# Softmax row sums taken from the weighted-value matmuls through a ones column in the value tile, with the evacuation, normalisation and tail buffers rearranged to match

A Trainium2 kernel in Tile, reviewed for correctness before it was run.

## The reference

~~~python
import jax, jax.numpy as jnp
from jax import lax
import numpy as np
D_MODEL = 1024
BATCH = 1
SEQ = 1024
DEPTH = 1
CHUNK = 64
N_META = 16
Q_BLOCK = 128
EPS = 1e-6
NEG_INF = -1e30
ROPE_BASE = 10000.0
FOX_HEADS = 8
FOX_HEAD_DIM = D_MODEL // (2 * FOX_HEADS)
FOX_WIDTH = FOX_HEADS * FOX_HEAD_DIM
MLA_HEADS = 8
MLA_NOPE_DIM = 64
MLA_ROPE_DIM = 32
MLA_V_DIM = D_MODEL // (2 * MLA_HEADS)
MLA_Q_RANK = D_MODEL // 4
MLA_KV_RANK = D_MODEL // 8
MLA_QK_DIM = MLA_NOPE_DIM + MLA_ROPE_DIM
MLA_WIDTH = MLA_HEADS * MLA_V_DIM
D_MIX = FOX_WIDTH + MLA_WIDTH
IN_SPLITS = (FOX_WIDTH, FOX_WIDTH, FOX_WIDTH, FOX_HEADS, FOX_WIDTH,
             MLA_Q_RANK, MLA_KV_RANK, MLA_ROPE_DIM, MLA_WIDTH)
D_IN = sum(IN_SPLITS)
kernel_name = "hybrid_fox_mla_parallel_heads"
def _rmsnorm(x, g):
    xf = x.astype(jnp.float32)
    r = lax.rsqrt(jnp.mean(xf * xf, axis=-1, keepdims=True) + EPS)
    return (xf * r * g.astype(jnp.float32)).astype(x.dtype)
def _rope(x, cos, sin):
    half = x.shape[-1] // 2
    x1, x2 = x[..., :half], x[..., half:]
    c, s = cos[None, :, None, :], sin[None, :, None, :]
    return jnp.concatenate([x1 * c - x2 * s, x1 * s + x2 * c], axis=-1)
def _chunk_id(p):
    return jnp.where(p < N_META, 0, 1 + (p - N_META) // CHUNK)
def _chunk_end(p):
    if p < N_META:
        return N_META
    return N_META + ((p - N_META) // CHUNK + 1) * CHUNK
def _block_sweep(q, k, v, scale, key_end, mask_and_bias):
    L = q.shape[1]
    outs = []
    for q0 in range(0, L, Q_BLOCK):
        kend = key_end(q0)
        s = jnp.einsum('bqhd,bkhd->bhqk', q[:, q0:q0 + Q_BLOCK], k[:, :kend]).astype(jnp.float32) * scale
        s = mask_and_bias(s, q0, kend)
        p = jax.nn.softmax(s, axis=-1).astype(v.dtype)
        outs.append(jnp.einsum('bhqk,bkhd->bqhd', p, v[:, :kend]))
    return jnp.concatenate(outs, axis=1)
def _layer(x, norm_pre, norm_post, w_in, b_f, q_norm, w_uq, kv_norm, w_ukv, w_out, cos, sin):
    B, L, _ = x.shape
    h = _rmsnorm(x, norm_pre)
    proj = h @ w_in
    (fq, fk, fv, f_logit, f_gate, c_q, c_kv, k_r, m_gate) = jnp.split(
        proj, np.cumsum(IN_SPLITS)[:-1].tolist(), axis=-1)
    fq = fq.reshape(B, L, FOX_HEADS, FOX_HEAD_DIM)
    fk = fk.reshape(B, L, FOX_HEADS, FOX_HEAD_DIM)
    fv = fv.reshape(B, L, FOX_HEADS, FOX_HEAD_DIM)
    log_f = jax.nn.log_sigmoid((f_logit + b_f).astype(jnp.float32))
    cum = jnp.cumsum(log_f, axis=1).transpose(0, 2, 1)
    def fox_mask_bias(s, q0, kend):
        qpos = q0 + jnp.arange(Q_BLOCK)
        kpos = jnp.arange(kend)
        decay = cum[:, :, q0:q0 + Q_BLOCK, None] - cum[:, :, None, :kend]
        return jnp.where(kpos[None, :] <= qpos[:, None], s + decay, NEG_INF)
    fox = _block_sweep(fq, fk, fv, FOX_HEAD_DIM ** -0.5,
                       lambda q0: q0 + Q_BLOCK, fox_mask_bias)
    fox = fox.reshape(B, L, FOX_WIDTH) * jax.nn.silu(f_gate)
    q = (_rmsnorm(c_q, q_norm) @ w_uq).reshape(B, L, MLA_HEADS, MLA_QK_DIM)
    q = jnp.concatenate([q[..., :MLA_NOPE_DIM], _rope(q[..., MLA_NOPE_DIM:], cos, sin)], axis=-1)
    kv = (_rmsnorm(c_kv, kv_norm) @ w_ukv).reshape(B, L, MLA_HEADS, MLA_NOPE_DIM + MLA_V_DIM)
    k_nope, mv = kv[..., :MLA_NOPE_DIM], kv[..., MLA_NOPE_DIM:]
    k_rope = _rope(k_r[:, :, None, :], cos, sin)
    k = jnp.concatenate([k_nope, jnp.broadcast_to(k_rope, (B, L, MLA_HEADS, MLA_ROPE_DIM))], axis=-1)
    def mla_mask(s, q0, kend):
        cq = _chunk_id(q0 + jnp.arange(Q_BLOCK))
        ck = _chunk_id(jnp.arange(kend))
        return jnp.where(ck[None, :] <= cq[:, None], s, NEG_INF)
    mla = _block_sweep(q, k, mv, MLA_QK_DIM ** -0.5,
                       lambda q0: min(L, _chunk_end(q0 + Q_BLOCK - 1)), mla_mask)
    mla = mla.reshape(B, L, MLA_WIDTH) * jax.nn.silu(m_gate)
    y = jnp.concatenate([fox, mla], axis=-1) @ w_out
    return x + _rmsnorm(y, norm_post)
def setup_inputs(seed: int = 0) -> dict:
    key = jax.random.key(seed)
    ks = jax.random.split(key, 14)
    n = jax.random.normal
    f32 = jnp.float32
    return {
        "x": n(ks[0], (BATCH, SEQ, D_MODEL), f32),
        "meta": n(ks[1], (N_META, D_MODEL), f32),
        "norm_pre": 1.0 + 0.05 * n(ks[2], (DEPTH, D_MODEL), f32),
        "norm_post": 1.0 + 0.05 * n(ks[3], (DEPTH, D_MODEL), f32),
        "w_in": n(ks[4], (DEPTH, D_MODEL, D_IN), f32) * D_MODEL ** -0.5,
        "b_f": 2.0 + 0.5 * n(ks[5], (DEPTH, FOX_HEADS), f32),
        "q_norm": 1.0 + 0.05 * n(ks[6], (DEPTH, MLA_Q_RANK), f32),
        "w_uq": n(ks[7], (DEPTH, MLA_Q_RANK, MLA_HEADS * MLA_QK_DIM), f32) * MLA_Q_RANK ** -0.5,
        "kv_norm": 1.0 + 0.05 * n(ks[8], (DEPTH, MLA_KV_RANK), f32),
        "w_ukv": n(ks[9], (DEPTH, MLA_KV_RANK, MLA_HEADS * (MLA_NOPE_DIM + MLA_V_DIM)), f32) * MLA_KV_RANK ** -0.5,
        "w_out": n(ks[10], (DEPTH, D_MIX, D_MODEL), f32) * D_MIX ** -0.5,
    }
def reference(x, meta, norm_pre, norm_post, w_in, b_f, q_norm, w_uq, kv_norm, w_ukv, w_out):
    B, S, D = x.shape
    L = S + N_META
    Lp = ((L + Q_BLOCK - 1) // Q_BLOCK) * Q_BLOCK
    h = jnp.concatenate([
        jnp.broadcast_to(meta.astype(x.dtype)[None], (B, N_META, D)),
        x,
        jnp.zeros((B, Lp - L, D), x.dtype)], axis=1)
    pos = jnp.arange(Lp, dtype=jnp.float32)
    inv_freq = ROPE_BASE ** (-jnp.arange(0, MLA_ROPE_DIM, 2, dtype=jnp.float32) / MLA_ROPE_DIM)
    ang = pos[:, None] * inv_freq[None, :]
    cos, sin = jnp.cos(ang).astype(x.dtype), jnp.sin(ang).astype(x.dtype)
    for l in range(DEPTH):
        h = _layer(h, norm_pre[l], norm_post[l], w_in[l], b_f[l], q_norm[l], w_uq[l],
                   kv_norm[l], w_ukv[l], w_out[l], cos, sin)
    return h[:, N_META:N_META + S]
_drawn_inputs = setup_inputs
def setup_inputs(seed=0):
    import zlib
    import numpy as np
    out = dict(_drawn_inputs(seed))
    spreads = {}
    factors = {'q_norm': 5.054, 'kv_norm': 3.14}
    for name, (base, spread) in spreads.items():
        noise = np.random.default_rng([zlib.crc32(name.encode()), seed]).standard_normal(out[name].shape)
        drawn = base * np.exp(spread * noise) if base else spread * noise
        out[name] = __import__('jax').numpy.asarray(drawn.astype(out[name].dtype))
    for name, factor in factors.items():
        out[name] = (out[name] * factor).astype(out[name].dtype)
    return out
~~~

## The kernel before

This version passed the check below.

Parts that the change does not touch are left out, as marked.

~~~python
import math
from collections import deque
from contextlib import ExitStack
import concourse.bass as bass
import concourse.tile as tile
from concourse import mybir
from concourse._compat import with_exitstack
from concourse.masks import make_identity
F32 = mybir.dt.float32
F32R = mybir.dt.float32r
BF16 = mybir.dt.bfloat16
F16 = mybir.dt.float16
I32 = mybir.dt.int32
AF = mybir.ActivationFunctionType
ALU = mybir.AluOpType
AX = mybir.AxisListType
PSUM = bass.MemoryType.PSUM
DRAM = bass.MemoryType.DRAM
P = 128
D = 1024
S = 1024
NM = 16
L = NM + S
NC = D // P
NT = S // P
H = 8
HD = 64
EPS = 1e-6
MASKED = -(2.0**100)
PSCALE = 32768.0
LN_PSCALE = 15 * math.log(2.0)
TOP = 2.0**-15
CAP = 64.0
NCUM = 3
LATQ, LATK = 8192.0, 2048.0
OUTK = 2.0**-30
CHUNKS = ((0, 346), (346, 346), (692, 348))
XA = NM + S // 2
XCHUNKS = ((0, 264), (264, 264), (XA, 512))
HALVES = ((0, 512), (512, 512))
COL_FQ, COL_FK, COL_FV, COL_F, COL_FG = 0, 512, 1024, 1536, 1544
COL_CQ, COL_CKV, COL_KR, COL_MG = 2056, 2312, 2440, 2472
@with_exitstack
def hybrid_kernel(ctx, tc, x, meta, norm_pre, norm_post, w_in, b_f, q_norm, w_uq, kv_norm, w_ukv, w_out,
# ... lines 45 to 47 left out
    V, A, G, T, SY = nc.vector, nc.scalar, nc.gpsimd, nc.tensor, nc.sync
    def pool(name, bufs=1, space=None, side=None):
# ... lines 50 to 55 left out
        return st.enter_context(tc.tile_pool(name=name, bufs=bufs, **kw)), st
    dram, dram_st = pool("dram", space=DRAM)
    ctx.enter_context(dram_st)
    lat_d = dram.tile([2, 4, P, L], F16, name="lat_d")
    vm_d = dram.tile([H, P, NT + 1, 2, HD], F16, name="vm_d")
    mg_d = dram.tile([4, P, S], F32, name="mg_d")
    cum_d = dram.tile([NCUM, H, L], F16, name="cum_d")
    y_d = dram.tile([6, P, D], F32, name="y_d")
    const, const_st = pool("const")
    ctx.enter_context(const_st)
    ident = const.tile([P, P], F32, name="ident")
    make_identity(nc, ident)
    ident16 = const.tile([P, P], BF16, name="ident16")
    V.tensor_copy(ident16, ident)
    tri = const.tile([P, P], BF16, name="tri")
    G.memset(tri, 0.0)
    G.affine_select(tri, tri, pattern=[[-1, P]], compare_op=ALU.is_ge, fill=MASKED, base=0, channel_multiplier=1)
    blk = const.tile([P, 64], BF16, name="blk")
    G.memset(blk, 0.0)
    G.memset(blk[0:64, :], MASKED)
    ones8f = const.tile([P, 1], F32, name="ones8f")
    G.memset(ones8f, 1.0)
    eps_t = const.tile([P, 1], F32, name="eps_t")
    V.memset(eps_t, EPS)
    tiny = const.tile([P, 1], F32, name="tiny")
    G.memset(tiny, 1e-30)
    ones16 = const.tile([P, P], BF16, name="ones16")
    G.memset(ones16, 1.0)
    inv_f = const.tile([P, 4], F32, name="inv_f")
    inv_m = const.tile([P, 4], F32, name="inv_m")
    inv_g = const.tile([P, 8], F32, name="inv_g")
    col = {}
    def column(name):
        col[name] = t = const.tile([P, 1], F32, name=name)
        return t
    EARLY = 4
    BLOCKS = [("f", 0), ("q", 0), ("q", 1), ("q", 2)] + [("q", h) for h in range(3, H)] + [("f", p) for p in (1, 2, 3)] + [
        ("m", p) for p in range(4)]
    PLACE = {b: k for k, b in enumerate(BLOCKS)}
    NB = len(BLOCKS)
    FOXB = slice(PLACE["q", 0], PLACE["q", H - 1] + 1)
    bsq = const.tile([P, NB], BF16, name="bsq")
    G.memset(bsq, 0.0)
    bsc, bisc, bgt = (const.tile([P, NB], F32, name=n) for n in ("bsc", "bisc", "bgt"))
    gq = const.tile([P, 2], F32, name="gq")
    gkv = const.tile([P, 1], F32, name="gkv")
    bf = const.tile([P, H], F32, name="bf")
    warm = const.tile([P, 1], F32, name="warm")
    A.activation(warm, eps_t, AF.Sqrt)
    V_pool, V_st = pool("vp", side="left")
    ctx.enter_context(V_st)
    Vt = V_pool.tile([P, NT + 1, H + 1, 2, HD], F16, name="Vt")
    xb_pool, xb_st = pool("xb", side="right")
    ctx.enter_context(xb_st)
    xBh = xb_pool.tile([P, NC, S // 2], F16, name="xBh")
    xBl = xb_pool.tile([P, NC, S // 2], F16, name="xBl")
    fw, fw_st = pool("fw", bufs=2, side="right")
    ctx.enter_context(fw_st)
    xa_pool, xat_st = pool("xat", side="right")
    xAh = xa_pool.tile([P, NC, XA], F16, name="xAh")
    xAl = xa_pool.tile([P, NC, XA], F16, name="xAl")
    def xT(lo, c, c0, n):
        t, o = (((xAh, xAl), 0), ((xBh, xBl), XA))[c0 >= XA]
        return t[lo][:, c, c0 - o : c0 - o + n]
    def split(raw, hi, lo, hi_eng, lo_eng):
        if hi_eng is A:
            A.copy(hi, raw)
        else:
            hi_eng.tensor_copy(hi, raw)
        lo_eng.tensor_tensor(lo, raw, hi.bitcast(F32) if hi.dtype == F32R else hi, ALU.subtract)
    def scaled_split(raw, scale, hi, lo):
        A.activation(hi, raw, AF.Copy, scale=scale)
        V.scalar_tensor_tensor(lo, raw, scale, hi, ALU.mult, ALU.subtract)
    def scale_of_squares(total, name, s=None, i=None):
        if s is None:
            s, i = column(name), column("i" + name)
        m = const.tile([P, total.shape[-1]], F32, name="m" + name)
# ... lines 133 to 140 left out
    def rsqrt_mean(pl, ss, tag, eps=eps_t):
        sd, r0, v, r = (pl.tile([P, ss.shape[-1]], F32, name=n, tag=n + tag, bufs=2) for n in ("sd", "r0", "v", "r"))
# ... lines 143 to 160 left out
    xTm = xa.tile([P, NC, P], F16, name="xTm")
    rnat = xa.tile([P, NT + 1, 64], F32, name="rnat")
    fnat = xa.tile([P, NT + 1, H], F32, name="fnat")
    W1 = 424
    w1h = a1.tile([P, NC, W1], F16, name="w1h")
    w1l = a1.tile([P, NC, W1], F16, name="w1l")
    w2h = a2.tile([P, NC, 512], F16, name="w2h")
    w2l = a2.tile([P, NC, 512], F16, name="w2l")
    wv = w_in[0].rearrange("(c p) n -> p c n", p=P)
    gB = xa.tile([P, D], F32, name="gB")
    wkv = w_ukv[0].rearrange("p (h k d) -> p k h d", k=2, d=HD)
    wv_h = xa.tile([P, H, HD], F16, name="wv_h")
    wv_l = xa.tile([P, H, HD], F16, name="wv_l")
    scale_f = xa.tile([P, 512], BF16, name="scale_f")
    scale_m = xa.tile([P, 512], BF16, name="scale_m")
    scale_fu = xa.tile([P, 512], BF16, name="scale_fu")
    scale_mu = xa.tile([P, 512], BF16, name="scale_mu")
    def total_of(sums, name):
        pt = ps_t.tile([P, 1], F32, name=name, tag="pt")
        T.matmul(pt, ones16, sums, start=True, stop=True)
        return pt
    def load_ukv(k):
        raw = fw.tile([P, 2, H, HD], F32, name="wkr", tag="wr", bufs=3)[:, 0]
# ... lines 184 to 187 left out
    def load_x(t):
        if t < 4:
            xt = xs.tile([P, D], F32, name=f"xt{t}", tag="xt", bufs=3)
        else:
            xt = fw.tile([P, D], F32, name=f"xt{t}", tag="wr", bufs=3)
# ... lines 193 to 201 left out
    def load_w(k, cols):
        pl, tag = ((fw, "wr"), (xa, "wr2"))[k % 2]
        raw = pl.tile([P, 2, 512], F32, name="wraw", tag=tag, bufs=3 if k % 2 == 0 else 5)
# ... lines 205 to 214 left out
    s1sq = xa.tile([P, 4], BF16, name="s1sq")
    def square_w1(k):
        junk = xa.tile([P, D], BF16, name="junk1", tag="vs", bufs=2)
        A.activation(junk[:, 0 : 2 * W1], raws[k][:, :, 0:W1], AF.Square, accum_out=s1sq[:, k : k + 1])
    def scale_w1():
        pt = ps_t.tile([P, 4], F32, name="w1sum", tag="pt")
# ... lines 221 to 227 left out
    def square_w2(k):
        for c in range(2 * k, 2 * k + 2):
            sq = xa.tile([P, 512], BF16, name="sq", tag="sq", bufs=2)
# ... lines 231 to 239 left out
    def natural_groups(pss, wh, wl, lo, n, c0=0, c1=NC):
# ... lines 241 to 252 left out
        for t, ps in pss:
            if t == 0:
                low = xa.tile([P, 512], F32, name="low", tag="vs", bufs=2)
                A.copy(low[96:P, 0:n], ps[64:96, lo : lo + n])
                V.tensor_tensor(ps[96:P, lo : lo + n], ps[96:P, lo : lo + n], low[96:P, 0:n], ALU.add)
    def norm(t):
        xt = xts[t]
        junk = xa.tile([P, D], BF16, name="junk", tag="vs", bufs=2)
        ss = xs.tile([P, 1], F32, name="ss", tag="ssx", bufs=2)
        if t == 1:
            s2 = xs.tile([P, 2], F32, name="s2x", tag="s2x", bufs=1)
# ... lines 264 to 269 left out
        rx = xs.tile([P, 1], F32, name="rx", tag="rx", bufs=2)
# ... lines 271 to 273 left out
    def turn(t):
        xt = xts.pop(t)
        for g in range(2):
            pt = ps_t.tile([P, 4, P], F32, name="pt", tag="pt")
# ... lines 278 to 288 left out
    def split_v(src, scale, hi, lo):
        vs = xa.tile([P, H, HD], F32, name="vs", tag="vs", bufs=2)
# ... lines 291 to 293 left out
    def column_scales(ss, n, scale):
        b = xa.tile([P, 512], F32, name="bound", tag="vs", bufs=2)
# ... lines 296 to 300 left out
    def inverse_scales(scale, inv):
        pt = ps_t.tile([P, 4], F32, name="pinv", tag="pt")
# ... lines 303 to 306 left out
    def psa(name):
        psn[0] += 1
        pl, tag = ((ps_a, "psa"), (ps_g, "g"))[psn[0] // 2 % 2]
        return pl.tile([P, 512], F32, name=name, tag=tag)
# ... lines 311 to 315 left out
    def latents_out(t, ps):
        nt = xs.tile([P, 448], F32, name="nt", tag="nt", bufs=2)
        junk = xa.tile([P, D], BF16, name="junk2", tag="vs", bufs=2)
        ss = xs.tile([P, 2], F32, name="ss2", tag="ss2", bufs=2)
# ... lines 320 to 325 left out
        rl = xs.tile([P, 2], F32, name="rl", tag="rl", bufs=2)
# ... lines 327 to 330 left out
        kr = xs.tile([P, 40], F32, name="kr", tag="kr", bufs=2)
        V.tensor_scalar(kr, ps[:, 384:424], col["iu1"], None, ALU.mult)
        t1 = xs.tile([P, 32], F32, name="t1", tag="t1", bufs=2)
        G.tensor_tensor(t1, kr[:, 0:32], rnat[:, t, 0:32], ALU.mult)
        t2 = xs.tile([P, 32], F32, name="t2", tag="t2", bufs=2)
# ... lines 336 to 342 left out
    def latents_T(t):
        nt = nts.pop(t)
        b0 = 2 if t == 0 else 0
        pt = ps_t.tile([P, 4, P], F32, name="pl", tag="pt")
        for b, c0 in ((0, 0), (1, 128), (2, 256), (3, 320)):
            if b >= b0:
                T.transpose(pt[:, b, :], nt[:, c0 : c0 + P], ident)
        lat = xs.tile([P, 2, 4, P], F16, name="lat", tag="lat", bufs=3)
        split(pt[:, b0:, :], lat[:, 0, b0:, :], lat[:, 1, b0:, :], A, V)
        if t == 0:
            for k in range(2):
                SY.dma_start(lat_d[k, 2:4, :, 0:NM].rearrange("b p k -> p b k"), lat[:, k, 2:4, 112:128])
        else:
            SY.dma_start(lat_d[:, :, :, NM + (t - 1) * P : NM + t * P].rearrange("h b p k -> p h b k"), lat)
        lts[t] = lat[:, 0, 2, :], lat[:, 1, 2, :]
    def latents_V(t):
        lh, ll = lts.pop(t)
        pv = psa("pv")
        T.matmul(pv, lh, wv_h.rearrange("p h d -> p (h d)"), start=True, stop=False)
        T.matmul(pv, lh, wv_l.rearrange("p h d -> p (h d)"), start=False, stop=False)
        T.matmul(pv, ll, wv_h.rearrange("p h d -> p (h d)"), start=False, stop=True)
        vm = xs.tile([P, H, 2, HD], F16, name="vm", tag="vm", bufs=1)
        split_v(pv, scale_mu, vm[:, :, 0, :], vm[:, :, 1, :])
        SY.dma_start(vm_d[:, :, t].rearrange("h p k d -> p h k d"), vm)
    def values_out(t, ps):
        split_v(ps, scale_fu, Vt[:, t, 1 : H + 1, 0, :], Vt[:, t, 1 : H + 1, 1, :])
# ... lines 369 to 374 left out
    def load_block(block, staged=False):
        kind, k = block
        segs = {"q": ((COL_FQ + k * HD, HD), (COL_FK + k * HD, HD)), "f": ((COL_FG + k * P, P),), "m": ((COL_MG + k * P, P),)}[kind]
        pl, tag, bufs = (xa, "wr2", 5) if staged else (fw, "wr", 3)
        raw = pl.tile([P, NC, P], F32, name="wr", tag=tag, bufs=bufs)
        o = 0
        for c0, n in segs:
            SY.dma_start(raw[:, :, o : o + n], wv[:, :, c0 : c0 + n], allow_slow_non_contiguous=True)
            o += n
        return raw
    def square_block(block, raw):
        k = PLACE[block]
        junk = xa.tile([P, D], BF16, name="junkb", tag="junkb", bufs=1)
        A.activation(junk, raw.rearrange("p c n -> p (c n)"), AF.Square, accum_out=bsq[:, k : k + 1])
    def scale_blocks(k0, k1):
        pt = ps_t.tile([P, NB], F32, name="bsum", tag="pt")
        T.matmul(pt[:, k0:k1], ones16, bsq[:, k0:k1], start=True, stop=True)
        scale_of_squares(pt[:, k0:k1], f"b{k0}", bsc[:, k0:k1], bisc[:, k0:k1])
    def block_parts(block, raw):
        k = PLACE[block]
        bturn[0] ^= 1
        pair = fw.tile([P, 2, NC, P], F16, name="wp", tag=("wh", "wl")[bturn[0]], bufs=2)
# ... lines 397 to 411 left out
    wuq = xa.tile([P, 2, 768], F32, name="wuq")
# ... lines 413 to 422 left out
    def keep_busy(n):
        pt = ps_t.tile([P, 512], F32, name="pw", tag="pt")
# ... lines 425 to 445 left out
    wsum = ps_t.tile([P, 512], F32, name="wsum", tag="pt")
# ... lines 447 to 478 left out
    usq = xa.tile([P, 512], BF16, name="usq", tag="sq", bufs=2)
    A.activation(usq, wvr.rearrange("p h d -> p (h d)"), AF.Square)
    latents(0)
    usum = ps_t.tile([P, 512], F32, name="usum", tag="pt")
# ... lines 483 to 503 left out
    FN = [P, NT + 1, H]
    lu = const.tile(FN, F32, name="lu")
    for t in range(4, NT + 1):
# ... lines 507 to 531 left out
        if t == 6:
            sums = xa.tile([P, 4], BF16, name="usums")
            for c in range(2):
                junk = xa.tile([P, D], BF16, name="junk3", tag="junkb", bufs=1)
                A.activation(junk[:, 0:768], wuq[:, c], AF.Square, scale=gq[:, c : c + 1], accum_out=sums[:, c : c + 1])
            junk = xa.tile([P, D], BF16, name="junk3", tag="junkb", bufs=1)
            A.activation(junk[:, 0:512], wkr0.rearrange("p h d -> p (h d)"), AF.Square, accum_out=sums[:, 2:3])
        if t == 7:
            pt = ps_t.tile([P, 4], F32, name="uqsum", tag="pt")
            T.matmul(pt[:, 0:3], ones16, sums[:, 0:3], start=True, stop=True)
            tot = const.tile([P, 2], F32, name="uqtot")
# ... lines 543 to 549 left out
    z = xa.tile(FN, F32, name="z")
    V.tensor_tensor(z, fnat, bf.unsqueeze(1).to_broadcast(FN), ALU.add)
    na = xa.tile(FN, F32, name="na")
    V.scalar_tensor_tensor(na, z, -1.0, z, ALU.mult, ALU.min)
    ee = xa.tile(FN, F32, name="ee")
    A.activation(ee, na, AF.Exp)
    uu = xa.tile(FN, F32, name="uu")
# ... lines 557 to 578 left out
    def mla_factors():
# ... lines 580 to 592 left out
        gqs = const.tile([P, 2], F32, name="gqs")
# ... lines 594 to 605 left out
    NBLK = 2 * (NT + 1) + 2
    STEPS = ((7, 0), (6, 1), (5, 2), (4, 3))
    ST = [[stp.tile([P, L], F16, name=f"st{b}{k}") for k in range(4)] for b in range(2)]
# ... lines 609 to 615 left out
    class Operands:
        def __init__(self, kind, load, parts, first=0, loaded=None):
            self.kind, self.load, self.parts, self.first, self.loaded = kind, load, parts, first, loaded
        def start(self):
# ... lines 620 to 638 left out
    def work(head, amount):
        credit[0] += amount
        prepare()
        while jobs and jobs[0][0] <= head and credit[0] > 0.0:
            prepare()
            c = next(jobs[0][2], None)
            if c is None:
                jobs.popleft()
                prepare()
# ... lines 648 to 652 left out
    def evacuate_later(fn):
        evacuate()
        evacs.append(fn)
    def product(name):
        evacuate()
        return ps_g.tile([P, 512], F32, name=name, tag="g")
    avs = ps_o.tile([P, 2, 2, HD], F32, name="avs")
    LAG = 3
    NPH = 3
    phs = [at.tile([P, NBLK * P], F16, name=f"ph{k}", tag=f"ph{k}", bufs=1) for k in range(NPH)]
    for ph in phs:
        G.memset(ph.rearrange("p (b k) -> p b k", k=P)[:, 0 : NT + 3 : NT + 2, 0:96], 0.0)
    WT = 344
    def scores(i, passes, mask, mask_w, s1):
        W = NM + P * (i + 1)
        if i < 3:
            parts = [s1[:, 0:W]]
            pieces = [(parts[0], 0, W)]
        else:
            W2 = W - WT if i == NT - 1 else W
            s2 = ps_s.tile([P, 2, 512], F32, name="s2", tag="s2")
            w0 = W2 // 2
            parts = [s2.rearrange("p a b -> p (a b)")[:, 512 - w0 : 512 - w0 + W2]]
            pieces = [(s2[:, 0, 512 - w0 : 512], 0, w0), (s2[:, 1, 0 : W2 - w0], w0, W2 - w0)]
            if W2 < W:
                parts.append(s1[:, 512 - WT : 512])
                pieces.append((parts[1], W2, WT))
        for pi, (o, k0, w) in enumerate(pieces):
            last = pi == len(pieces) - 1
            for q, (sta, mov) in enumerate(passes):
                T.matmul(o, sta[:, i * P : (i + 1) * P], mov[:, k0 : k0 + w],
                         start=q == 0, stop=q == len(passes) - 1 and not last)
            if last:
                T.matmul(o[:, w - mask_w : w], ident16, mask, start=False, stop=True)
        return parts
    def peaks(parts_a, parts_b, inv):
        nb = at.tile([P, 3], F32, name="nb", tag="nb", bufs=4)
        for k, part in zip((0, 2), parts_a):
            V.tensor_reduce(nb[:, k : k + 1], part, AX.X, ALU.max, negate=True)
        V.tensor_reduce(nb[:, 1:2], parts_b[0], AX.X, ALU.max, negate=True)
        if len(parts_a) == 2:
            V.tensor_tensor(nb[:, 0:1], nb[:, 0:1], nb[:, 2:3], ALU.min)
        nbs = at.tile([P, 2], F32, name="nbs", tag="nbs", bufs=4)
        V.tensor_scalar(nbs, nb[:, 0:2], inv, LN_PSCALE, ALU.mult, ALU.add)
        return nbs[:, 0:1], nbs[:, 1:2]
    def exponentials(i, parts, nb, inv, pr, sums):
        c0 = 0
        for part, c in zip(parts, (i, NT)):
            c1 = c0 + part.shape[-1]
            A.activation(pr[:, c0:c1], part, AF.Exp, bias=nb, scale=inv, accum_out=sums[:, c : c + 1])
            c0 = c1
    B0 = NT + 2
    def high(i, pr, ph):
        W = NM + P * (i + 1)
        if i == 0:
            V.tensor_copy(ph[:, 112 : 112 + W], pr)
        else:
            A.copy(ph[:, 112 : 112 + W], pr)
    def low(i, pr, ph, lo):
        W = NM + P * (i + 1)
        V.tensor_tensor(lo, pr[:, NM:W], ph[:, P : P + W - NM], ALU.subtract)
    def weighted(av, i, hi, lo, vh):
        n = i + 1
        avf = av.rearrange("p t d -> p (t d)")
        for j in range(n + 1):
            if j > 0:
                T.matmul(avf[:, 0:HD], lo[:, j - 1, :], Vt[:, j, vh, 0], start=False, stop=False)
            T.matmul(avf, hi[:, j, :], Vt[:, j, vh].rearrange("p t d -> p (t d)"), start=j == 0, stop=j == n)
    def head_end(onat, hh, sums):
        V.tensor_tensor(sums[:, NT - 1 : NT], sums[:, NT - 1 : NT], sums[:, NT : NT + 1], ALU.add)
        rs = at.tile([P, NT], F32, name="rs", tag="rs", bufs=2)
        V.reciprocal(rs, sums[:, 0:NT])
        o = onat[:, :, hh * HD : (hh + 1) * HD]
        G.tensor_tensor(o, o, rs.unsqueeze(2).to_broadcast([P, NT, HD]), ALU.mult)
# ... lines 727 to 730 left out
    ogF = gp.tile([P, 4, 2, S], F16, name="ogF")
    wo1 = gp.tile([P, 4, 2, D], F16, name="wo1")
    def og_part(p, k):
        return ogF[:, p, k, :] if p < 4 else (xBh, xBl)[k].rearrange("p c n -> p (c n)")[:, (p - 4) * S : (p - 3) * S]
    def pair_end(onat, pr_i):
        def half(z):
            ps = product("pso")
            for k in range(4):
                T.transpose(ps[:, k * P : (k + 1) * P], onat[:, 4 * z + k, :], ident)
            og = at.tile([P, 512], F32, name="og", tag="og", bufs=2)
            V.scalar_tensor_tensor(og, ps, OUTK, gates[pr_i, z], ALU.mult, ALU.mult)
            split(og, *(og_part(pr_i, k)[:, z * 512 : (z + 1) * 512] for k in range(2)), A, G)
        for z in range(2):
            extras[now[0] + 1 + z] = lambda z=z: half(z)
    def extra():
        fn = extras.pop(now[0], None)
        if fn is not None:
            fn()
    steps = {}
    def step(first):
        now[0] += 1
        n = now[0]
        if first is not None:
            (ia, ib), passes, mask, mask_w, inv, sums = first[0:6]
            s1 = ps_1.tile([P, 512], F32, name="s1", tag="s1") if ib < 3 else None
            sc = [scores(i, passes, mask, mask_w, s1) for i in (ia, ib)]
            nbs = peaks(*sc, inv)
            wa, wb = NM + P * (ia + 1), NM + P * (ib + 1)
            pr = at.tile([P, wa + wb], F32, name="pr", tag="pr", bufs=2)
            prs = pr[:, 0:wa], pr[:, wa : wa + wb]
            for i, x, nb, p in reversed(list(zip((ia, ib), sc, nbs, prs))):
                exponentials(i, x, nb, inv, p, sums)
            ph = phs[n % NPH]
            la, lb = (B0 + ib + 2) * P, (ia + 2) * P
            los = ph[:, la : la + (ia + 1) * P], ph[:, lb : lb + (ib + 1) * P]
            steps[n] = dict(t=(ia, ib), pr=prs, prw=pr, ph=ph, phs=(ph, ph[:, B0 * P :]), los=los, rest=first[6:])
        evacuate()
        prev = steps.get(n - 1)
        if prev is not None:
            for i, p, h, l in zip(prev["t"], prev["pr"], prev["phs"], prev["los"]):
                low(i, p, h, l)
            ph, n1 = prev["ph"].rearrange("p (b k) -> p b k", k=P), prev["prw"].rearrange("p (b k) -> p b k", k=NM)
            w0 = 1 + 8 * (prev["t"][0] + 1)
            G.tensor_tensor(ph[:, 0 : B0 + 1 : B0, 96:112], n1[:, 0 : w0 + 1 : w0, :],
                            ph[:, 0 : B0 + 1 : B0, 112:128], ALU.subtract)
            prev["pT"] = at.tile([P, NBLK * P], F16, name="pT", tag="pT", bufs=3).rearrange("p (b k) -> p b k", k=P)
            SY.dma_start_transpose(prev["pT"], prev["ph"])
        if first is not None:
            for i, p, h in zip((ia, ib), prs, steps[n]["phs"]):
                high(i, p, h)
        for fn in agenda.pop(n, ()):
            fn()
        old = steps.pop(n - LAG, None)
        if old is not None:
            (ia, ib), pT = old["t"], old["pT"]
            vh, onat, hh, after = old["rest"]
            weighted(avs[:, 1], ia, pT, pT[:, B0 + ib + 2 :, :], vh)
            weighted(avs[:, 0], ib, pT[:, B0:, :], pT[:, ia + 2 :, :], vh)
            V.tensor_reduce(onat[:, ib : ia + 1 : ia - ib, hh * HD : (hh + 1) * HD], avs.rearrange("p i t d -> p i d t"),
                            AX.X, ALU.add)
            if after is not None:
                after(ia, ib)
    def run_head(head, vh, hh, passes, mask, mask_w, inv, onat, after, each=None):
        sums = at.tile([P, NT + 1], F32, name="sums", tag="sums", bufs=2)
        def end(ia, ib):
            head_end(onat, hh, sums)
            if after is not None:
                after()
        ends = [None] * (len(STEPS) - 1) + [end]
        if each is not None:
            ends = [lambda ia, ib: each(ia, ib, sums)] * len(STEPS)
        total = sum(j[1] for j in jobs if j[0] == head)
        for k, tiles in enumerate(STEPS):
            step((tiles, passes, mask, mask_w, inv, sums, vh, onat, hh, ends[k]))
            work(head, 0.6 * total / len(STEPS))
            extra()
            work(head, 0.4 * total / len(STEPS))
        credit[0] = 1e9
        work(head, 0.0)
# ... lines 810 to 812 left out
    def load_w(block, w):
        if block in early:
            w[:] = early.pop(block)
            return None
        st = []
        return Operands("w", lambda: st.append(load_block(block)), lambda: w.__setitem__(slice(None), block_parts(block, st[0])))
    def chan_group(ps, w, c0, n):
        hi, lo = w
        for c in range(NC):
            T.matmul(ps[:, 0:n], hi[:, c, :], xT(0, c, c0, n), start=c == 0, stop=False)
            T.matmul(ps[:, 0:n], hi[:, c, :], xT(1, c, c0, n), start=False, stop=False)
            T.matmul(ps[:, 0:n], lo[:, c, :], xT(0, c, c0, n), start=False, stop=c == NC - 1)
            if c in (1, 3, 5):
                yield n / 400.0
    def decays():
        ident8, ones8 = ident[0:H, 0:H], ones16[0:H, :]
        ncum = fw.tile([P, L], F32, name="ncum", tag="wr", bufs=3)[0:H]
        s1 = ps_1.tile([P, 512], F32, name="pf1", tag="s1")
        T.transpose(s1[0:H, 0:P], lu[:, 0, :], ident)
        V.tensor_tensor_scan(ncum[:, 0:NM], ones8f[0:H].to_broadcast([H, NM]), s1[0:H, 112:128], 0.0, ALU.mult, ALU.subtract)
        pf = ps_s.tile([P, 2, 512], F32, name="pf", tag="s2")
# ... lines 834 to 837 left out
        cmh = const.tile([P, 2], F32, name="cmh")[0:H]
        V.tensor_scalar(cmh[:, 0:1], ncum[:, L - 1 : L], 2.0**-20, None, ALU.max)
        V.tensor_scalar(cmh[:, 0:1].bitcast(I32), cmh[:, 0:1].bitcast(I32), 0x7F800000, None, ALU.bitwise_and)
        dg = const.tile([P, H], BF16, name="dg")[0:H]
        V.tensor_scalar(dg, ident8, cmh[:, 0:1], None, ALU.mult)
        cm = ps_s.tile([P, 2, 512], F32, name="cm", tag="s2")[:, 0, 0:H]
        T.matmul(cm, ones8, dg, start=True, stop=True)
        e = const.tile([P, 5, H], F32, name="fe")
# ... lines 846 to 857 left out
        cparts = [at.tile([P, NBLK * P], F16, name=f"cp{k}", tag="pT", bufs=3)[0:H, 0:L] for k in range(NCUM)]
# ... lines 859 to 867 left out
    fox_c, fox_qc, fox_inv = (const.tile([P, H], F32, name=n) for n in ("fox_c", "fox_qc", "fox_inv"))
    lp, lp_st = pool("lp", side="left")
    ck = [lp.tile([P, L], F16, name=f"ck{k}") for k in range(2)]
    rq_t = lp.tile([P, S], F32, name="rq_t")
    wk_h = lp.tile([P, H, HD], F16, name="wk_h")
    wk_l = lp.tile([P, H, HD], F16, name="wk_l")
# ... lines 874 to 907 left out
    def gate_job(kind, p4, zs):
# ... lines 909 to 911 left out
        def gen():
            for z in zs:
                ps = product("psg")
                yield from chan_group(ps, w, NM + 512 * z, 512)
                e = at.tile([P, 512], F32, name="ge", tag="ge", bufs=1)
                A.activation(e, ps, AF.Tanh, scale=bgt[:, k : k + 1])
                if kind == "f":
                    def evac(e=e, ps=ps, z=z):
                        gates[p4, z] = g = at.tile([P, 512], F32, name="gate", tag="gate", bufs=4)
# ... lines 921 to 928 left out
    GATES = ((("f", 0, (0, 1)),), (("m", 0, (0,)), ("m", 1, (0,))), (("f", 1, (0, 1)),), (("m", 2, (0,)), ("m", 3, (0,))), (("f", 2, (0,)), ("f", 2, (1,))), (("m", 0, (1,)),), (("f", 3, (0, 1)),))
# ... lines 930 to 939 left out
    wo_sq = const.tile([P, 16], BF16, name="wo_sq")
    wo_s, wo_inv = (const.tile([P, 3], F32, name=f"wo_{n}") for n in "si")
    wo_f = const.tile([P, 3, 4], F32, name="wo_f")
    def load_wo(half, z, raws, pl=None):
        for k in range(2):
            raw = (gp if pl is None else pl).tile([P, 2, 512], F32, name="wor", tag="wor" if pl is None else "wr", bufs=2 if pl is None else 3)
            SY.dma_start(raw, wo_v[:, 4 * half + 2 * k : 4 * half + 2 * k + 2, z * 512 : (z + 1) * 512], allow_slow_non_contiguous=True)
            raws.append(raw)
    def square_wo(half, z, raws, k0, k1):
        for c in range(4):
            junk = at.tile([P, 512], BF16, name="junkw", tag="junkw", bufs=1)
# ... lines 951 to 978 left out
    def mla_q(h):
        QH, QL = ST[h % 2][0:2]
        w = []
        def load():
            raw = mp.tile([P, 2, P], F32, name="wqr", tag="wqr", bufs=1)
# ... lines 984 to 987 left out
        def parts():
            raw = w[0]
            hi = mp.tile([P, 2, P], F16, name="wqh", tag="wqh", bufs=2)
            lo = mp.tile([P, 2, P], F16, name="wql", tag="wql", bufs=2)
# ... lines 992 to 996 left out
        def gen(c0, n):
# ... lines 998 to 1003 left out
            def evac():
                qt = mp.tile([P, 512], F32, name="qt", tag="qt", bufs=2)
# ... lines 1006 to 1011 left out
    def mla_k(pair):
        def gen(c0, n):
# ... lines 1014 to 1027 left out
            yield 0.8
        return [(0.8, gen(c0, n), None) for c0, n in CHUNKS]
    ism, cmk, rqs, gqs, gkvs = mla_factors()
    wkr = []
    def load_wk():
        wkr.append(at.tile([P, 512], F32, name="wkr", tag="og", bufs=2).rearrange("p (h d) -> p h d", d=HD))
# ... lines 1034 to 1039 left out
    def load_values(h):
        SY.dma_start(Vt[:, :, h], vm_d[h])
    later(3, lambda: load_values(0))
    for h in range(H - 1):
        pr_i, hh = divmod(h, 2)
        later(len(STEPS) + LAG + 1, lambda h=h: load_values(h + 1))
        if h == H - 3:
            for k in range(2):
                later(1 + k, lambda k=k: load_latent(ck[k], k, 2))
            later(3, load_wk)
            later(4, split_wk)
        if hh == 0:
            onat = at.tile([P, NT, P], F32, name="onat", tag="onat", bufs=2)
# ... lines 1053 to 1063 left out
    cqh = mp.tile([P, 2, S], F16, name="cqh")
    cql = mp.tile([P, 2, S], F16, name="cql")
    KS3 = [(ST[0][2], ST[0][3]), (mp.tile([P, L], F16, name="kh2"), mp.tile([P, L], F16, name="kl2")),
           (ST[1][2], ST[1][3])]
    KSET = (0, 1, 2, 0, 1, 2, 1, 0)
    def out_group(ps, t, z, c0, c1, first, last, n0=0, n=512):
        for c in range(c0, c1):
            hi, lo = (og_part(c, k)[:, t * P : (t + 1) * P] for k in range(2))
# ... lines 1072 to 1076 left out
    NE = 4
    def early_out(t, z):
        def gen():
            ps = product("psy")
            out_group(ps, t, z, 0, NE, 0, NE - 1)
            if t >= 6:
                if z == 0:
                    late[t] = fin.tile([P, D], F32, name=f"late{t}")
                A.activation(late[t][:, z * 512 : (z + 1) * 512], ps, AF.Copy, scale=wo_inv[:, z : z + 1])
            else:
                ys = at.tile([P, 512], F32, name="ys", tag="ys", bufs=1)
# ... lines 1088 to 1101 left out
    for s in range(2):
        later(3 + s, lambda s=s: load_rope(s))
    q1 = mla_q(1)
    for j in in_turn("qqg", q=q1, g=[gate_job("m", p, (1,)) for p in (3,)]):
        add_job(H, *j)
    ojobs = deque((t, z) for t in range(NT) for z in range(2))
    NJOBS = (0, 0, 3, 2, 3, 2, 2, 4)
    for h in range(1, H):
# ... lines 1110 to 1115 left out
    QS, KS, Q2, K2 = ST[1]
    run_head(H - 1, H, 1, ((QS, KS), (Q2, K2)), tri, P, fox_inv[:, H - 1 : H], onat, lambda o=onat: pair_end(o, 3))
    load_rope(2)
    chains = deque()
    ended = []
    def tiles_end(ia, ib, sums):
        if ia == NT - 1:
            V.tensor_tensor(sums[:, ia : ia + 1], sums[:, ia : ia + 1], sums[:, NT : NT + 1], ALU.add)
        both = slice(ib, ia + 1, ia - ib)
        rs = at.tile([P, 2], F32, name="rs2", tag="rs2", bufs=2)
        V.reciprocal(rs, sums[:, both])
        o = onat[:, both, HD:P]
        V.tensor_tensor(o, o, rs.unsqueeze(2).to_broadcast([P, 2, HD]), ALU.mult)
        ended.append(sums)
        def chain():
            ps = ps_1.tile([P, 512], F32, name="pso", tag="s1")
            og = at.tile([P, 512], F32, name="og", tag="og", bufs=2)
            for k, t in enumerate((ib, ia)):
                c = slice(k * P, (k + 1) * P)
                T.transpose(ps[:, c], onat[:, t, :], ident)
                V.scalar_tensor_tensor(og[:, c], ps[:, c], OUTK, gates[7, t // 4][:, t % 4 * P : (t % 4 + 1) * P],
                                       ALU.mult, ALU.mult)
            hi, lo = (og_part(7, k).rearrange("p (t k) -> p t k", k=P)[:, both, :] for k in range(2))
            split(og[:, 0 : 2 * P].rearrange("p (t k) -> p t k", k=P), hi, lo, A, V)
        chains.append(chain)
    for h in range(H):
        p4, hh = divmod(h, 2)
        if hh == 0:
            onat = at.tile([P, NT, P], F32, name="onatm", tag="onat", bufs=2)
        else:
            def load_gate(p4=p4):
                for z in range(2):
                    gates[4 + p4, z] = g = at.tile([P, 512], F32, name="gatem", tag="gate", bufs=4)
                    SY.dma_start(g, mg_d[p4][:, z * 512 : (z + 1) * 512])
            later(2, load_gate)
        if h == H - 2:
            raws2 = {z: [] for z in range(2)}
            later(1, lambda: load_wo(1, 0, raws2[0]))
            later(2, lambda: load_wo(1, 1, raws2[1], fw))
            later(4, lambda: square_wo(1, 0, raws2[0], 0, 8))
        if h == H - 1:
            lp_st.close()
            mp_st.close()
            fin, fin_st = pool("fin", side="right")
            ctx.enter_context(fin_st)
            wo2 = fin.tile([P, 4, 2, D], F16, name="wo2")
            later(1, lambda: square_wo(1, 1, raws2[1], 4, 8))
            later(2, lambda: scale_wo(1, 0, 8))
            for z in range(2):
                for k in range(2):
                    later(2 + z, lambda z=z, k=k: parts_wo(1, z, k, raws2[z], wo2))
        QH, QL = ST[h % 2][0:2]
        KH, KL = KS3[KSET[h]]
        last = (lambda o=onat, p=4 + p4: pair_end(o, p)) if hh else None
        run_head(H + h, h, hh, ((QH, KH), (QL, KH), (QH, KL)), blk, 64, ism, onat, last, tiles_end if h == H - 1 else None)
    tl, tl_st = pool("tl", side="left")
    ctx.enter_context(tl_st)
    gpost = fin.tile([P, D], F32, name="gpost")
    SY.dma_start(gpost, norm_post[0:1, :].to_broadcast([P, D]))
    rows = {}
    slots = deque([(None, "row", 1), (at, "onat", 2)] + [(at, "pr", 2)] * 2 + [(at, f"ph{k}", 1) for k in range(NPH)]
                  + [(at, "pT", 3)] * 3 + [(at, "onat", 2), (None, "row", 1)] + [(at, "pr", 2)] * 2 + [(at, f"ph{k}", 1) for k in range(NPH)])
    def row(name):
        pl, tag, bufs = slots.popleft()
        if pl is None:
            return fin.tile([P, D], F32, name=name, tag="row", bufs=1)
        w = {"onat": D, "pr": 2 * NM + 9 * P}.get(tag, NBLK * P // 2)
        return pl.tile([P, w], F32, name=name, tag=tag, bufs=bufs)[:, 0:D]
    def load_rows(t):
        if t < 6:
            y1 = row("y1")
            SY.dma_start(y1, y_d[t])
        else:
            y1 = late[t]
        xr = row("xr")
        SY.dma_start(xr, x[0, t * P : (t + 1) * P, :])
        rows[t] = y1, xr
    def load_late(t):
        if t == order[-1]:
            pss[t] = None, [(ps_g.tile([P, 512], F32, name="psf", tag="g"), 0, 512),
                            (ps_g.tile([P, 512], F32, name="psf", tag="g")[:, 0:256], 512, 256),
                            (ps_1.tile([P, 512], F32, name="psf", tag="s1")[:, 0:256], 768, 256)]
        else:
            ps = ps_s.tile([P, 2, 512], F32, name="psf", tag="s2")
            pss[t] = ps.rearrange("p a b -> p (a b)"), [(ps[:, 0, :], 0, 512), (ps[:, 1, :], 512, 512)]
    def products(t, c0, c1):
        for ps, n0, n in pss[t][1]:
            out_group(ps, t, n0 // 512, max(c0, NE), c1, NE, 7, n0 % 512, n)
    def final(t):
# ... lines 1205 to 1207 left out
        ss = tl.tile([P, 4], F32, name="ssm", tag="ssm", bufs=2)
        junk = at.tile([P, D], BF16, name="junkm", tag="ge", bufs=1)
        end = t in order[-2:]
        yg = row("yg") if end else y1
        for k, (ps, n0, n) in enumerate(pieces):
# ... lines 1213 to 1217 left out
            if k == 1:
                V.scalar_tensor_tensor(ss[:, 3:4], ss[:, 0:1], EPS, ss[:, 1:2], ALU.add, ALU.add)
        if whole is not None:
            r = rsqrt_mean(tl, ss[:, 0:1], "y")
        else:
            r = rsqrt_mean(tl, ss[:, 2:3], "y", ss[:, 3:4])
        for n0, n in HALVES if whole is None else ((0, D),):
            sl = slice(n0, n0 + n)
            if end:
                V.scalar_tensor_tensor(y1[:, sl], yg[:, sl], r, xr[:, sl], ALU.mult, ALU.add)
            else:
                V.scalar_tensor_tensor(y1, y1, r, gpost, ALU.mult, ALU.mult)
                G.tensor_tensor(y1, y1, xr, ALU.add)
            SY.dma_start(out[0, t * P : (t + 1) * P, sl], y1[:, sl])
    pss = {}
    order = [t for pair in STEPS for t in pair]
    for t in order[:2]:
        load_late(t)
    step(None)
    for t in order[:3]:
        load_rows(t)
    chains.popleft()()
    products(order[0], 0, 7)
    step(None)
    A.activation(warm, ended[0][:, 3:4], AF.Sqrt)
    chains.popleft()()
    for k, t in enumerate(order):
        products(t, 0 if k else 7, 8)
        final(t)
# ... lines 1247 to 1250 left out
        if k == 1:
            step(None)
        if k in (1, 3):
            chains.popleft()()
_INS = ['x', 'meta', 'norm_pre', 'norm_post', 'w_in', 'b_f', 'q_norm', 'w_uq', 'kv_norm', 'w_ukv', 'w_out']
def _rope_tables():
    import numpy as np
    pos = np.arange(L, dtype=np.float32)
    inv = (10000.0 ** (-np.arange(0, 32, 2, dtype=np.float64) / 32.0)).astype(np.float32)
    ang = (pos[:, None] * inv[None, :]).astype(np.float64)
    c, s = np.cos(ang).astype(np.float32), np.sin(ang).astype(np.float32)
# ... lines 1262 to 1269 left out
def kernel(**inputs):
# ... lines 1271 to 1276 left out
    for name, a in [(n, inputs[n]) for n in _INS] + [("rope_nat", nat), ("rope_q", q)]:
        a = _np.ascontiguousarray(a)
        arrays[f"in_{name}"] = a
        args.append(nc.dram_tensor(f"in_{name}", a.shape, mybir.dt.from_np(a.dtype), kind="ExternalInput").ap())
    o = nc.dram_tensor("out_0", (1, S, D), F32, kind="ExternalOutput").ap()
# ... lines 1282 to 1286 left out
~~~

## The change

The value tile gains a column of ones beside each head's high half, so the matmuls that form the weighted values also produce the softmax denominator in a 65th PSUM column. The low half of the values accumulates into the same 64 columns, so one ScalarE copy replaces the VectorE reduction, and the exponentials no longer need an accumulator output. Each head is normalised from a staging tile `ona` into `onat`. In the tail, row buffers move from the `fin` pool to the idle `wh` slots, and the square-root table is warmed right after the last exponentials.

~~~diff
--- before.py
+++ after.py
@@ -103,9 +103,10 @@
     warm = const.tile([P, 1], F32, name="warm")
     A.activation(warm, eps_t, AF.Sqrt)
     V_pool, V_st = pool("vp", side="left")
     ctx.enter_context(V_st)
-    Vt = V_pool.tile([P, NT + 1, H + 1, 2, HD], F16, name="Vt")
+    Vt = V_pool.tile([P, NT + 1, H + 1, 2 * HD + 2], F16, name="Vt")
+    G.memset(Vt[:, :, :, 2 * HD :], 1.0)
     xb_pool, xb_st = pool("xb", side="right")
     ctx.enter_context(xb_st)
     xBh = xb_pool.tile([P, NC, S // 2], F16, name="xBh")
     xBl = xb_pool.tile([P, NC, S // 2], F16, name="xBl")
@@ -361,12 +362,12 @@
         T.matmul(pv, lh, wv_h.rearrange("p h d -> p (h d)"), start=True, stop=False)
         T.matmul(pv, lh, wv_l.rearrange("p h d -> p (h d)"), start=False, stop=False)
         T.matmul(pv, ll, wv_h.rearrange("p h d -> p (h d)"), start=False, stop=True)
         vm = xs.tile([P, H, 2, HD], F16, name="vm", tag="vm", bufs=1)
-        split_v(pv, scale_mu, vm[:, :, 0, :], vm[:, :, 1, :])
+        split_v(pv, scale_mu, vm[:, :, 1, :], vm[:, :, 0, :])
         SY.dma_start(vm_d[:, :, t].rearrange("h p k d -> p h k d"), vm)
     def values_out(t, ps):
-        split_v(ps, scale_fu, Vt[:, t, 1 : H + 1, 0, :], Vt[:, t, 1 : H + 1, 1, :])
+        split_v(ps, scale_fu, Vt[:, t, 1 : H + 1, HD : 2 * HD], Vt[:, t, 1 : H + 1, 0:HD])
     def values(t):
         ps = psa("ps2")
         natural_groups([(t, ps)], w2h, w2l, 0, 512)
         values_out(t, ps)
@@ -655,9 +656,9 @@
         evacs.append(fn)
     def product(name):
         evacuate()
         return ps_g.tile([P, 512], F32, name=name, tag="g")
-    avs = ps_o.tile([P, 2, 2, HD], F32, name="avs")
+    avs = ps_o.tile([P, 2, HD + 1], F32, name="avs")
     LAG = 3
     NPH = 3
     phs = [at.tile([P, NBLK * P], F16, name=f"ph{k}", tag=f"ph{k}", bufs=1) for k in range(NPH)]
     for ph in phs:
@@ -694,13 +695,13 @@
             V.tensor_tensor(nb[:, 0:1], nb[:, 0:1], nb[:, 2:3], ALU.min)
         nbs = at.tile([P, 2], F32, name="nbs", tag="nbs", bufs=4)
         V.tensor_scalar(nbs, nb[:, 0:2], inv, LN_PSCALE, ALU.mult, ALU.add)
         return nbs[:, 0:1], nbs[:, 1:2]
-    def exponentials(i, parts, nb, inv, pr, sums):
+    def exponentials(parts, nb, inv, pr):
         c0 = 0
-        for part, c in zip(parts, (i, NT)):
+        for part in parts:
             c1 = c0 + part.shape[-1]
-            A.activation(pr[:, c0:c1], part, AF.Exp, bias=nb, scale=inv, accum_out=sums[:, c : c + 1])
+            A.activation(pr[:, c0:c1], part, AF.Exp, bias=nb, scale=inv)
             c0 = c1
     B0 = NT + 2
     def high(i, pr, ph):
         W = NM + P * (i + 1)
@@ -712,19 +713,18 @@
         W = NM + P * (i + 1)
         V.tensor_tensor(lo, pr[:, NM:W], ph[:, P : P + W - NM], ALU.subtract)
     def weighted(av, i, hi, lo, vh):
         n = i + 1
-        avf = av.rearrange("p t d -> p (t d)")
         for j in range(n + 1):
+            vl, v1 = Vt[:, j, vh, 0:HD], Vt[:, j, vh, HD : 2 * HD + 1]
+            T.matmul(av, hi[:, j, :], v1, start=j == 0, stop=False)
             if j > 0:
-                T.matmul(avf[:, 0:HD], lo[:, j - 1, :], Vt[:, j, vh, 0], start=False, stop=False)
-            T.matmul(avf, hi[:, j, :], Vt[:, j, vh].rearrange("p t d -> p (t d)"), start=j == 0, stop=j == n)
-    def head_end(onat, hh, sums):
-        V.tensor_tensor(sums[:, NT - 1 : NT], sums[:, NT - 1 : NT], sums[:, NT : NT + 1], ALU.add)
+                T.matmul(av, lo[:, j - 1, :], v1, start=False, stop=False)
+            T.matmul(av[:, 0:HD], hi[:, j, :], vl, start=False, stop=j == n)
+    def head_end(onat, hh, ona):
         rs = at.tile([P, NT], F32, name="rs", tag="rs", bufs=2)
-        V.reciprocal(rs, sums[:, 0:NT])
-        o = onat[:, :, hh * HD : (hh + 1) * HD]
-        G.tensor_tensor(o, o, rs.unsqueeze(2).to_broadcast([P, NT, HD]), ALU.mult)
+        V.reciprocal(rs, ona[:, :, HD])
+        G.tensor_tensor(onat[:, :, hh * HD : (hh + 1) * HD], ona[:, :, 0:HD], rs.unsqueeze(2).to_broadcast([P, NT, HD]), ALU.mult)
     extras = {}
     gates = {}
     gp, gp_st = pool("gp", side="left")
     ctx.enter_context(gp_st)
@@ -746,25 +746,26 @@
         fn = extras.pop(now[0], None)
         if fn is not None:
             fn()
     steps = {}
+    last_pr = [None]
     def step(first):
         now[0] += 1
         n = now[0]
         if first is not None:
-            (ia, ib), passes, mask, mask_w, inv, sums = first[0:6]
+            (ia, ib), passes, mask, mask_w, inv = first[0:5]
             s1 = ps_1.tile([P, 512], F32, name="s1", tag="s1") if ib < 3 else None
             sc = [scores(i, passes, mask, mask_w, s1) for i in (ia, ib)]
             nbs = peaks(*sc, inv)
             wa, wb = NM + P * (ia + 1), NM + P * (ib + 1)
-            pr = at.tile([P, wa + wb], F32, name="pr", tag="pr", bufs=2)
+            pr = last_pr[0] = at.tile([P, wa + wb], F32, name="pr", tag="pr", bufs=2)
             prs = pr[:, 0:wa], pr[:, wa : wa + wb]
-            for i, x, nb, p in reversed(list(zip((ia, ib), sc, nbs, prs))):
-                exponentials(i, x, nb, inv, p, sums)
+            for x, nb, p in reversed(list(zip(sc, nbs, prs))):
+                exponentials(x, nb, inv, p)
             ph = phs[n % NPH]
             la, lb = (B0 + ib + 2) * P, (ia + 2) * P
             los = ph[:, la : la + (ia + 1) * P], ph[:, lb : lb + (ib + 1) * P]
-            steps[n] = dict(t=(ia, ib), pr=prs, prw=pr, ph=ph, phs=(ph, ph[:, B0 * P :]), los=los, rest=first[6:])
+            steps[n] = dict(t=(ia, ib), pr=prs, prw=pr, ph=ph, phs=(ph, ph[:, B0 * P :]), los=los, rest=first[5:])
         evacuate()
         prev = steps.get(n - 1)
         if prev is not None:
             for i, p, h, l in zip(prev["t"], prev["pr"], prev["phs"], prev["los"]):
@@ -782,27 +783,26 @@
             fn()
         old = steps.pop(n - LAG, None)
         if old is not None:
             (ia, ib), pT = old["t"], old["pT"]
-            vh, onat, hh, after = old["rest"]
+            vh, ona, after = old["rest"]
             weighted(avs[:, 1], ia, pT, pT[:, B0 + ib + 2 :, :], vh)
             weighted(avs[:, 0], ib, pT[:, B0:, :], pT[:, ia + 2 :, :], vh)
-            V.tensor_reduce(onat[:, ib : ia + 1 : ia - ib, hh * HD : (hh + 1) * HD], avs.rearrange("p i t d -> p i d t"),
-                            AX.X, ALU.add)
+            A.copy(ona[:, ib : ia + 1 : ia - ib, :], avs)
             if after is not None:
                 after(ia, ib)
     def run_head(head, vh, hh, passes, mask, mask_w, inv, onat, after, each=None):
-        sums = at.tile([P, NT + 1], F32, name="sums", tag="sums", bufs=2)
+        ona = at.tile([P, NT, HD + 1], F32, name="ona", tag="ona", bufs=2)
         def end(ia, ib):
-            head_end(onat, hh, sums)
+            head_end(onat, hh, ona)
             if after is not None:
                 after()
         ends = [None] * (len(STEPS) - 1) + [end]
         if each is not None:
-            ends = [lambda ia, ib: each(ia, ib, sums)] * len(STEPS)
+            ends = [lambda ia, ib: each(ia, ib, ona)] * len(STEPS)
         total = sum(j[1] for j in jobs if j[0] == head)
         for k, tiles in enumerate(STEPS):
-            step((tiles, passes, mask, mask_w, inv, sums, vh, onat, hh, ends[k]))
+            step((tiles, passes, mask, mask_w, inv, vh, ona, ends[k]))
             work(head, 0.6 * total / len(STEPS))
             extra()
             work(head, 0.4 * total / len(STEPS))
         credit[0] = 1e9
@@ -1037,9 +1037,9 @@
         V.tensor_scalar(wkr[0], wkr[0], gkvs, None, ALU.mult)
         split(wkr[0], wk_h, wk_l, A, V)
         V.tensor_scalar(rq_t, rq_t, rqs, None, ALU.mult)
     def load_values(h):
-        SY.dma_start(Vt[:, :, h], vm_d[h])
+        SY.dma_start(Vt[:, :, h, 0 : 2 * HD], vm_d[h].rearrange("p t k d -> p t (k d)"))
     later(3, lambda: load_values(0))
     for h in range(H - 1):
         pr_i, hh = divmod(h, 2)
         later(len(STEPS) + LAG + 1, lambda h=h: load_values(h + 1))
@@ -1116,24 +1116,20 @@
     QS, KS, Q2, K2 = ST[1]
     run_head(H - 1, H, 1, ((QS, KS), (Q2, K2)), tri, P, fox_inv[:, H - 1 : H], onat, lambda o=onat: pair_end(o, 3))
     load_rope(2)
     chains = deque()
-    ended = []
-    def tiles_end(ia, ib, sums):
-        if ia == NT - 1:
-            V.tensor_tensor(sums[:, ia : ia + 1], sums[:, ia : ia + 1], sums[:, NT : NT + 1], ALU.add)
+    def tiles_end(ia, ib, ona):
         both = slice(ib, ia + 1, ia - ib)
         rs = at.tile([P, 2], F32, name="rs2", tag="rs2", bufs=2)
-        V.reciprocal(rs, sums[:, both])
-        o = onat[:, both, HD:P]
-        V.tensor_tensor(o, o, rs.unsqueeze(2).to_broadcast([P, 2, HD]), ALU.mult)
-        ended.append(sums)
+        V.reciprocal(rs, ona[:, both, HD])
+        V.tensor_tensor(onat[:, both, HD:P], ona[:, both, 0:HD], rs.unsqueeze(2).to_broadcast([P, 2, HD]), ALU.mult)
         def chain():
             ps = ps_1.tile([P, 512], F32, name="pso", tag="s1")
             og = at.tile([P, 512], F32, name="og", tag="og", bufs=2)
             for k, t in enumerate((ib, ia)):
+                T.transpose(ps[:, k * P : (k + 1) * P], onat[:, t, :], ident)
+            for k, t in enumerate((ib, ia)):
                 c = slice(k * P, (k + 1) * P)
-                T.transpose(ps[:, c], onat[:, t, :], ident)
                 V.scalar_tensor_tensor(og[:, c], ps[:, c], OUTK, gates[7, t // 4][:, t % 4 * P : (t % 4 + 1) * P],
                                        ALU.mult, ALU.mult)
             hi, lo = (og_part(7, k).rearrange("p (t k) -> p t k", k=P)[:, both, :] for k in range(2))
             split(og[:, 0 : 2 * P].rearrange("p (t k) -> p t k", k=P), hi, lo, A, V)
@@ -1172,15 +1168,13 @@
     ctx.enter_context(tl_st)
     gpost = fin.tile([P, D], F32, name="gpost")
     SY.dma_start(gpost, norm_post[0:1, :].to_broadcast([P, D]))
     rows = {}
-    slots = deque([(None, "row", 1), (at, "onat", 2)] + [(at, "pr", 2)] * 2 + [(at, f"ph{k}", 1) for k in range(NPH)]
-                  + [(at, "pT", 3)] * 3 + [(at, "onat", 2), (None, "row", 1)] + [(at, "pr", 2)] * 2 + [(at, f"ph{k}", 1) for k in range(NPH)])
+    slots = deque([(fw, "wh", 2), (at, "onat", 2)] + [(at, "pr", 2)] * 2 + [(at, f"ph{k}", 1) for k in range(NPH)]
+                  + [(at, "pT", 3)] * 3 + [(at, "onat", 2), (fw, "wh", 2)] + [(at, "pr", 2)] * 2 + [(at, f"ph{k}", 1) for k in range(NPH)])
     def row(name):
         pl, tag, bufs = slots.popleft()
-        if pl is None:
-            return fin.tile([P, D], F32, name=name, tag="row", bufs=1)
-        w = {"onat": D, "pr": 2 * NM + 9 * P}.get(tag, NBLK * P // 2)
+        w = {"onat": D, "wh": D, "pr": 2 * NM + 9 * P}.get(tag, NBLK * P // 2)
         return pl.tile([P, w], F32, name=name, tag=tag, bufs=bufs)[:, 0:D]
     def load_rows(t):
         if t < 6:
             y1 = row("y1")
@@ -1233,14 +1227,14 @@
     order = [t for pair in STEPS for t in pair]
     for t in order[:2]:
         load_late(t)
     step(None)
+    A.activation(warm, last_pr[0][:, 0:1], AF.Sqrt)
     for t in order[:3]:
         load_rows(t)
     chains.popleft()()
     products(order[0], 0, 7)
     step(None)
-    A.activation(warm, ended[0][:, 3:4], AF.Sqrt)
     chains.popleft()()
     for k, t in enumerate(order):
         products(t, 0 if k else 7, 8)
         final(t)
~~~

## The check

The check is the build for the chip, then a run in the instruction-level simulator with its race detector on. The run must end, and the outputs must be finite and agree with the reference within bounds. The ways it can end:

A. it passes
B. a data race: two accesses to the same memory (SBUF, PSUM or DRAM) that nothing orders, a PSUM bank conflict among them
C. a semaphore race: a wait that different increments can meet, or an increment or clear that is not ordered with a wait and can change what the wait sees
D. deadlock or hang: instructions wait on each other for ever, whether the build finds the cycle, the simulator stops, or the run times out
E. NaN or inf turns up in an output or on the way
F. wrong values: finite, but they differ from the reference by more than the check allows
G. a read of memory that was never written or still holds another tile's data, or an access out of bounds
H. the build refuses the kernel: no space, an operand or instruction that the hardware rules do not allow, or a check of the builder such as low-precision accumulation
I. the chip stops the program with an error

## The review, before the run

**PSUM accumulation in `avs` (first risk).** The tile is now `[P, 2, HD + 1]` F32, 520 bytes, inside one bank.
- `T.matmul(av, hi[:, j, :], v1, start=j == 0, stop=False)` comes first and covers all 65 columns. It clears the bank's bits and sets every column that later matmuls add to.
- The second group's start clears the first group's bits. The first group has already finished and its data stay.
- The matmul with the final stop writes only `av[:, 0:HD]`, not column 64. `scores` already does this: its last stop covers only `o[:, w - mask_w : w]`. For tiles (7, 0) another start then hits the same `s1` bank, and that code passed. The Trainium skill's PSUM page also says `last_mm` has no effect.
- `avs[:, 1]` starts at byte 260, a multiple of four. A width of 65 needs no pairing for F16 operands.

**Denominator.**
- Blocks j ≥ 1 contribute hi·1 and lo·1.
- Block 0 has no `lo` matmul, but its rows 96–111 hold the meta tokens' low parts and rows 112–127 the high parts. Rows 0–95 are zeroed by the `phs` memset. Ones in every row therefore give hi + lo.
- The 32768 scale is in both numerator and denominator and cancels. The peak probability is 32768, below the F16 limit, and the sum is at least about that.

**Value layout.**
- Rows are `[lo 64 | hi 64 | 1 | 1]`.
- `values_out` writes hi to `HD : 2 * HD` and lo to `0:HD`.
- `vm` puts hi at k = 1 and lo at k = 0. `load_values` copies `(k d)` into `0 : 2 * HD`, so the order agrees.
- Neither path touches columns 128–129. `G.memset(Vt[:, :, :, 2 * HD :], 1.0)` covers all nine t and nine head slots, including slot 0.
- DMA runs stay at 256 bytes.

**Python plumbing.** The step tuple is tiles, passes, mask, mask_w, inv, vh, ona, after. `first[0:5]` and `first[5:]` split it correctly, and `old["rest"]` unpacks three items. The slice `ib : ia + 1 : ia - ib` gives (ib, ia), matching `avs[:, 0]` and `avs[:, 1]`.

**`ona` lifetime.** It has two buffers. A head's last reader runs three steps into the next head, before that head's first copy. The third head waits only for finished work. All eight tiles are written before `head_end`, and `tiles_end` reads only the pair just copied.

**`onat`.** It is now written only at normalisation. Head 6's half is written before head 7's first `tiles_end`. The transposes read both halves afterwards.

**Tail.**
- `last_pr[0]` is the (4, 3) tile. The warm activation is issued after `low` has used it and before `load_rows` takes the `pr` slots. Values lie between 0 and 32768, so Sqrt is finite.
- The `wh` slots are 4096 bytes, equal to `[P, D]` F32. `fw` stays open, and the last gate weights have been consumed.
- There are 17 slots for 16 row requests. The second `wh` row no longer waits for the first.

**SBUF space (least trusted).** `Vt` grows 324 bytes. `ona` adds 4160 and `sums` leaves. `fin` loses 4096.
- Tail: about +290 bytes net.
- MLA heads before `lp` and `mp` close: about +4.4 KB with nothing given back.
- From the visible tiles, that phase comes to roughly: `at` 70.3 KB, `gp` 41.0, `fw` 28.9, `Vt` 21.1, `mp` 19.5, `st` 16.6, `xb` 16.4, `lp` 10.3, constants 3.7. The sum is about 227.8 KB.
- The old tail already needed about 226.7 KB by the same count. The build must therefore allow more than 208 KiB, plausibly the full 229,376 bytes.
- About 1.5 KB remains for tiles in the omitted lines. The visible helpers likely need little more.

**Ordering.** All new edges run between tiles that Tile tracks. The ScalarE copy waits on PE work traced just before it, for the pair started three steps earlier, so no cycle forms.

**Numerics.** Adding V_lo into the same fp32 columns costs rounding near 2^-24 per step.

Chances: A 0.80, B 0.02, C 0.01, D 0.03, E 0.01, F 0.03, G 0.02, H 0.07, I 0.01.

Forecast: A

## The result

The version passed the check. It also gave the right result on a Trainium2 chip.

## Which parts matter

Each of these was run through the same check:

- the change without its part at lines 786 to 804 (from `vh, onat, hh, after = old["rest"]`) of the kernel before: was refused by the build ("ValueError: too many values to unpack (expected 4) /   line 1278, in kernel: hybrid_kernel(tc, *args, o) /   line 1061, in hybrid_kernel: run_head(h, h + 1, hh, ((QS, KS), (Q2, K2)), tri, P, fox_inv[:, h : h + 1], onat,")

## Why

The change moves the softmax denominator from `accum_out` on the exponentials into column 64 of the weighted-value matmuls. Four places carried the risk.

**PSUM groups.** In `weighted`, the first matmul issued is `T.matmul(av, hi[:, j, :], v1, start=j == 0, stop=False)`, and it covers all 65 columns.
- Every later matmul of the group writes a subset of those columns without start, so it adds.
- The low half of V lands in `av[:, 0:HD]` and leaves column 64 alone.
- The two groups share one bank, but `avs[:, 1]` is finished before `avs[:, 0]` starts. By the Trainium skill's PSUM page, a start clears the written-bits and not the data, so the finished sums survive until `A.copy(ona[:, ib : ia + 1 : ia - ib, :], avs)`.
- On the chip, by the same page, a start on the `av[:, 0:HD]` matmul of block 0 as well would have overwritten the high-part sums there. There it would also have cleared column 64's bit, so block 1 would replace block 0's share of the denominator (not run).

**Layout of the values.** Each row is now low 64, high 64, then ones.
- `values_out` writes high to `HD : 2 * HD` and low to `0:HD`. The `vm` tile has its two indices swapped to match.
- `load_values` stops at `2 * HD`, so the ones written by `G.memset(Vt[:, :, :, 2 * HD :], 1.0)` survive each reload of a slot.
- Swapping only one of the two writers would have exchanged the halves for one kind of head. Column 64 would still be right while low probabilities times low values replaced low probabilities times high values (not run).

**Numerator and denominator.** Both are built from the same rounded F16 halves of the probabilities.
- In block 0, rows 96 to 111 carry the meta tokens' low parts and rows 112 to 127 their high parts. Rows 0 to 95 are zero from the `phs` memset.
- A single column of ones therefore counts high plus low there, with no extra matmul.
- The scale of 32768 is in both and cancels.

**Buffers.** `ona` has two buffers and four steps per head, with `LAG = 3`.
- Numbering one head's steps 1 to 4, its last pair is copied at step 7, and the next head's first copy comes at step 8. The two heads use different buffers in any case.
- In the tail, the Sqrt warm-up reads `last_pr[0][:, 0:1]` before `load_rows` asks for `pr` slots. That value is an Exp output, so the root is finite.
- A `wh` slot holds 4096 bytes, exactly a row of 1024 F32 values. There are 17 slot entries for 16 requests.

**The part left out.** The run without the part at lines 786 to 804 was refused with "too many values to unpack (expected 4)". The old tuple has ten entries, so `rest=first[5:]` holds five, and the old line unpacks four. This shows that the slice in `step` must change together with the tuple that `run_head` builds and the line that unpacks the rest. It says nothing about PSUM, layout or numerics.

**Not settled.** The build accepted the SBUF plan, but no run shows how many bytes remain. No run removes the ones column, the swapped halves or the moved warm-up alone, so each of those accounts rests on the code. The size of the output error is not shown either.

## On a chip

A simulator pass leaves open whether the chip treats shared-bank groups the same way, here two starts in one bank and a column 64 that never sees a stop. For this version the result reports a right answer on a Trainium2 chip, and the skill's PSUM page says that a start clears bits only and that `last_mm` has no observable effect. Nothing shown covers other inputs or repeated runs.

## The review in hindsight

The forecast was right. The deciding step was the order inside `weighted`: the review saw that the start matmul "comes first and covers all 65 columns", that the second start only clears bits of a finished group, and that `scores` already ends a group with a narrower stop. It also followed the ones column past both writers and past `load_values`, which closed one possible source of wrong values.

The tuple count in "Python plumbing" turned out to be the one point a run isolates. The review's split at `first[0:5]` and `first[5:]` is the same count that makes the partial version fail.

The space estimate was sensible. It argued from the old version's own total, about 226.7 KB, that the build must allow more than 208 KiB, so the extra 4.4 KB in the MLA heads could fit. The pass confirms that it fits, though not the 1.5 KB margin.

One gap is small but real. The numerics line weighs only the fp32 rounding of the added low products. It does not say that the denominator is now the sum of rounded F16 halves in place of the fp32 exponentials. The numerator uses the same halves, so both carry the same rounding and the check passed, but that comparison deserved a line.

## What to carry to other kernels

Follow every writer of the widened tile, DMA reloads included, to see that the constant column survives and that reordered halves are swapped in all of them. When fields leave a tuple passed between functions, count its entries at the producer, the slice and the unpack; the run with one part left out failed at exactly that.
